# A change to a kernel

A Trainium2 kernel in raw Bass. Each change is traced through the code before it is run; then its result is given, and at the end why.

## The inputs

From the reference program:

~~~python
D_MODEL = 1024
BATCH = 1
SEQ = 256
DEPTH = 1
POOL_GROUPS = 4
POOL_WINDOWS = (2, 4, 8, 16)
POOL_GROUP_W = 128
POOL_W = POOL_GROUPS * POOL_GROUP_W
POOL_OUT_GROUP_W = D_MODEL // POOL_GROUPS
ATTN_HEADS = 16
HEAD_DIM = 64
ATTN_W = ATTN_HEADS * HEAD_DIM
Q_BLOCK = 128
N_BRANCH = 2
IN_W = POOL_W + 3 * ATTN_W + ATTN_HEADS + N_BRANCH * D_MODEL
PEER_HEADS = 8
N_KEYS = 128
N_EXPERTS = N_KEYS * N_KEYS
PEER_HALF = 128
PEER_KEY_DIM = 2 * PEER_HALF
PEER_TOPK = 16
TOK_CHUNK = 128
N_MOD = 6
EPS = 1e-6
NEG_INF = -1e30
DEPTH_2 = 2
N_A_LAYERS = DEPTH_2 // 2
N_B_LAYERS = DEPTH_2 - N_A_LAYERS
D_FF = 2816
RWKV_HEAD = 64
RWKV_HEADS = D_MODEL // RWKV_HEAD
LORA_DECAY = 64
LORA_AAA = 64
LORA_GATE = 160
RWKV_LN_EPS = 64e-5
N_SHIFT_MIX = 6
DIFF_HEAD = 64
DIFF_HEADS = D_MODEL // (2 * DIFF_HEAD)
DIFF_V_HEAD = 2 * DIFF_HEAD
NORM_EPS = 1e-6
SUBLN_EPS = 1e-5
_drawn_inputs = setup_inputs
def setup_inputs(seed=0):
    out = dict(first_inputs(seed))
    for name, value in second_inputs(seed + 1).items():
        if name != "x":
            out[name + "_2"] = value
    return out
def setup_inputs(seed=0):
    import zlib
    import numpy as np
    out = dict(_drawn_inputs(seed))
    spreads = {}
    factors = {'norm1_g': 3.675,
     'pool_scale': 4.824,
     'norm2_g': 8.656,
     'ffn_norm_2': 3.25,
     'mix_norm_2': 4.357,
     'rwkv_w1_2': 7.176,
     'rwkv_w2_2': 6.918,
     'rwkv_a0_2': 4.648,
     'rwkv_k_k_2': 64.0,
     'rwkv_k_a_2': 8.0,
     'rwkv_ln_g_2': 64.0,
     'rwkv_ln_b_2': 64.0,
     'kv_norm_2': 44.414,
     'k_norm_2': 52.389,
     'diff_q_norm_2': 64.0,
     'diff_subln_2': 64.0,
     'diff_lambda_2': 3.587}
    for name, (base, spread) in spreads.items():
        noise = np.random.default_rng([zlib.crc32(name.encode()), seed]).standard_normal(out[name].shape)
        drawn = base * np.exp(spread * noise) if base else spread * noise
        out[name] = __import__('jax').numpy.asarray(drawn.astype(out[name].dtype))
    for name, factor in factors.items():
        out[name] = (out[name] * factor).astype(out[name].dtype)
    return out
~~~

## The kernel

This version passes the check below. Parts that the changes do not touch are left out, as marked.

~~~python
import math
from contextlib import ExitStack
import concourse.bass as bass
from concourse import mybir
F32 = mybir.dt.float32
F32R = mybir.dt.float32r
U32 = mybir.dt.uint32
I32 = mybir.dt.int32
ALU = mybir.AluOpType
ACT = mybir.ActivationFunctionType
AXX = mybir.AxisListType.X
P = 128
# ... lines 13 to 15 left out
TT = T // P
WRING = 3
SLOTW = 2048
# ... lines 19 to 21 left out
HEADS, DH = 16, 64
# ... lines 23 to 32 left out
PHASES = [("mod", 24), ("w_in", 22), ("w_out", 4), ("query", 8), ("ffn0", 33), ("rkv", 12), ("rwkv_o", 4),
          ("ffn1", 33), ("kv", 8), ("ffn2", 33), ("diff_q", 4), ("diff_o", 4), ("ffn3", 33)]
BASE, NSLOTS = {}, 0
for _name, _count in PHASES:
    BASE[_name] = NSLOTS
    NSLOTS += _count
def projection_number(n):
    return n - 33 * sum(n >= BASE[f"ffn{f}"] + 33 for f in range(4))
VEC_A = ["mu0", "mu1", "mu2", "mu3", "mu4", "mu5", "ffn0", "ffn1", "ffn2", "ffn3", "mix0", "mix1",
         "norm1_g", "norm2_g", "pool_scale", "w0"]
VEC_B = ["a0", "k_k", "k_a", "r_k", "ln_g", "ln_b", "kv_norm"]
COL = {name: KT * i for i, name in enumerate(VEC_A + VEC_B)}
COL["k_norm"], COL["q_norm"], COL["subln"] = (KT * (len(VEC_A) + len(VEC_B)) + i for i in range(3))
NVEC_B = KT * len(VEC_B) + 3
NVEC = P + NVEC_B
class Order:
    def __init__(self, engine, done):
        self.engine, self.done, self.count = engine, done, 0
    def __call__(self, instruction):
        instruction.then_inc(self.done, 1)
        self.count += 1
# ... lines 54 to 60 stand in the diff
            return ctx.enter_context(nc.sbuf_tensor(name, shape, dt))
        sems = {}
        def S(name):
            if name not in sems:
                sems[name] = ctx.enter_context(nc.semaphore(name))
            return sems[name]
        w_raw = [sb(f"w_raw{i}", [P, SLOTW]) for i in range(WRING)]
        w_hi = [sb(f"w_hi{i}", [P, SLOTW], F32R) for i in range(WRING)]
        w_lo = [sb(f"w_lo{i}", [P, SLOTW], F32R) for i in range(WRING)]
        x = sb("x", [P, TT, D])
        hf = sb("hf", [P, KT, T])
        hh = sb("hh", [P, KT, T], F32R)
        hl = sb("hl", [P, KT, T], F32R)
        act_hi = sb("act_hi", [P, 512], F32R)
        act_lo = sb("act_lo", [P, 512], F32R)
        big = sb("big", [P, 8 * SLOTW])
        aux = sb("aux", [P, 6400])
        ident = sb("ident", [P, P])
        ones = sb("ones", [P, T])
# ... lines 80 to 87 left out
        w_f = sb("w_f", [P, KT, HEADS])
# ... lines 89 to 119 left out
        logf, cumf, negf, ftmp = (aux[0:HEADS, 4096 + i * T:4096 + (i + 1) * T] for i in range(4))
        att_s = big[:, 7 * SLOTW:7 * SLOTW + 2 * 384].rearrange("p (b n) -> p b n", b=2)
        att_pT = big[:, 7 * SLOTW + 768:7 * SLOTW + 2 * 768].rearrange("p (b n) -> p b n", b=2)
        b_f = small[0:HEADS, 64:65]
        att_stat = small[:, 96:96 + 8 * 2].rearrange("p (b n) -> p b n", b=2)
        def slot_source(n):
            for name, count in PHASES:
                if BASE[name] <= n < BASE[name] + count:
                    j = n - BASE[name]
                    break
            def columns(w, c0):
                return w.rearrange("(k p) c -> p k c", p=P)[:, :, c0:c0 + CW]
            if name == "mod":
                return columns(A["w_mod"][0], j * CW)
            if name == "w_in":
                starts = [512 + CW * i for i in range(12)] + [0, 256] + [3600 + CW * i for i in range(8)]
                return columns(A["w_in"][0], starts[j])
            if name == "w_out":
                return columns(A["w_out"][0], j * CW)
            if name == "query":
                return columns(A["peer_w_query"][0], j * CW)
            if name == "rkv":
                return columns(A["rwkv_w_rkv_2"][0, j // 4], (j % 4) * CW)
            if name == "rwkv_o":
                return columns(A["rwkv_w_o_2"][0], j * CW)
            if name == "kv":
                return columns(A["w_kv_2"], j * CW)
            if name == "diff_q":
                return columns(A["diff_w_q_2"][0], j * CW)
            return columns(A["diff_w_o_2"][0], j * CW)
# ... lines 150 to 156 left out
        def ffn_sp(sp, f):
            base = BASE[f"ffn{f}"]
            w_in = A["ffn_w_in_2"][f // 2, f % 2].rearrange("(k p) c -> p k c", p=P)
            w_out = A["ffn_w_out_2"][f // 2, f % 2].rearrange("(a p) d -> p a d", p=P)
# ... lines 161 to 164 left out
            def o(n, i, r):
                load_slot(sp, n, r, w_out[:, bass.ds(i * 2, 2), :])
            g(base, 0, base % WRING)
            u(base + 1, 0, (base + 1) % WRING)
            with sp.Fori(0, FTILES - 1) as i:
                n = i * 3 + (base + 2)
                g(n, i + 1, (base + 2) % WRING)
                u(n + 1, i + 1, (base + 3) % WRING)
                o(n + 2, i, (base + 4) % WRING)
            o(base + 32, FTILES - 1, (base + 32) % WRING)
        def split_hi(act, n, i, loaded):
            act.wait_ge(S(f"w_loaded{i}"), loaded)
            if not (isinstance(n, int) and n < WRING):
                act.wait_ge(S("slot_done"), n - (WRING - 1))
            act.activation(w_hi[i][:, :], w_raw[i][:, :], ACT.Copy).then_inc(S("w_hi"), 1)
        def split_lo(dve, n, i):
            dve.wait_ge(S("w_hi"), n + 1)
            dve.tensor_tensor(w_lo[i][:, :], w_raw[i][:, :], w_hi[i][:, :].bitcast(F32), ALU.subtract)\
               .then_inc(S("w_lo"), 1)
        class HiStream:
# ... lines 185 to 191 stand in the diff
        class LoStream:
# ... lines 193 to 199 stand in the diff
            number = projection_number(n)
            b = bank[number % 2]
            wh, wl = slot_view(w_hi[n % WRING]), slot_view(w_lo[n % WRING])
            pe.wait_ge(S("w_lo"), n + 1)
            if number >= 2:
                pe.wait_ge(S(f"proj_free{number % 2}"), number // 2)
            for part in range(1 if mode == "M" else 2):
                for k in range(KT):
                    for m, (wp, ap) in enumerate(((wh, hi), (wh, lo), (wl, hi))):
                        if mode == "F":
                            lhs, rhs = wp[:, k, part * P:(part + 1) * P], ap[:, k, :]
                        else:
                            lhs, rhs = ap[:, k, part * P:(part + 1) * P], wp[:, k, :]
                        mm = pe.matmul(b[:, part * CW:(part + 1) * CW], lhs, rhs, start=(k == 0 and m == 0),
                                       stop=(mode != "M" and k == KT - 1 and m == 2))
            if mode == "M":
                j = n - BASE["mod"]
                mm = pe.matmul(b[:, 0:CW], ones[0:1, 0:P], b_mod_row[:, j * CW:(j + 1) * CW], start=False, stop=True)
# ... lines 218 to 253 left out
                for k in (2 * kp, 2 * kp + 1):
                    src = bank[4 + kp][:, (k % 2) * T:(k % 2 + 1) * T]
                    if bias is None:
                        v = dve.tensor_scalar(hf[:, k, :], src, scale(k), None, ALU.mult)
                    else:
                        v = dve.tensor_scalar(hf[:, k, :], src, scale(k), bias(k), ALU.mult, ALU.add)
                v.then_inc(S("norm_hf"), 1)
            if n in SPLIT:
                for half in range(2):
                    dve.wait_ge(S("norm_hh"), 4 * SPLIT.index(n) + 2 * half + 2)
                    k0 = 4 * half
                    dve.tensor_tensor(hl[:, k0:k0 + 4, :], hf[:, k0:k0 + 4, :], hh[:, k0:k0 + 4, :].bitcast(F32),
                                      ALU.subtract).then_inc(S("act_split"), 1)
        SPLIT = [0, 1, 2, 4, 5, 6, 7, 8]
        XREADY = {1: 4, 2: 6, 3: 10, 4: 14, 5: 18, 6: 18, 7: 22, 8: 26}
        SPLITS = {}
        _total = 0
        for _step, _n in [("norm0", 2), ("y1", 1), ("norm1", 2), ("norm2", 2), ("mix_r", 1), ("mix_k", 1),
                          ("mix_v", 1), ("rwkv_y", 1), ("norm4", 2), ("norm5", 2), ("norm6", 2), ("norm7", 2),
# ... lines 273 to 282 stand in the diff
            norm_pe(pe, norm)
            pe.wait_ge(S("act_split"), SPLITS[f"norm{norm}"])
            def up(n, i, r, b, freed):
                pe.wait_ge(S("w_lo"), n + 1)
                if not (isinstance(i, int) and i + f == 0):
                    pe.wait_ge(S(freed), i + FTILES * f)
                wh, wl = slot_view(w_hi[r]), slot_view(w_lo[r])
                for part in range(2):
                    for k in range(KT):
                        for m, (wp, ap) in enumerate(((wh, hh), (wh, hl), (wl, hh))):
                            mm = pe.matmul(b[:, part * T:(part + 1) * T], wp[:, k, part * P:(part + 1) * P],
                                           ap[:, k, :], start=(k == 0 and m == 0), stop=(k == KT - 1 and m == 2))
                mm.then_inc(S("slot_done"), 1)
            def down(n, i, r, first, last):
                pe.wait_ge(S("w_lo"), n + 1)
                pe.wait_ge(S("ffn_act"), i + (FTILES * f + 1))
                wh = w_hi[r][:, :].rearrange("p (a d) -> p a d", a=2)
                wl = w_lo[r][:, :].rearrange("p (a d) -> p a d", a=2)
                for tt in range(TT):
# ... lines 302 to 320 left out
        def ffn_act(act, f, hi):
            base = BASE[f"ffn{f}"]
            norm_act(act, {0: 2, 1: 4, 2: 6, 3: 8}[f], hi)
            hi.upto(base + 1)
# ... lines 325 to 340 left out
            def split_static(n, j, i):
                hi.upto(n)
# ... lines 343 to 345 left out
            hi.upto(base + 2)
            silu(0, base)
            hi.upto(base + 3)
# ... lines 349 to 352 left out
            hi.next = base + 2 + 3 * (FTILES - 2) + 2
            step(FTILES - 2, split_static)
            hi.upto(base + 34)
        def ffn_dve(dve, f, lo):
            base = BASE[f"ffn{f}"]
            n_norm = {0: 2, 1: 4, 2: 6, 3: 8}[f]
            norm_dve(dve, n_norm, lambda k: col(f"ffn{f}", k))
            lo.upto(base + 1)
# ... lines 361 to 377 left out
            def split_static(n, j):
                lo.upto(n)
            def split_loop(n, j):
                split_lo(dve, n, (base + 2 + j) % WRING)
            lo.upto(base + 2)
            mult(0, base + 1)
            lo.upto(base + 3)
# ... lines 385 to 388 left out
            lo.next = base + 2 + 3 * (FTILES - 2) + 2
            step(FTILES - 2, split_static)
            lo.upto(base + 34)
# ... lines 392 to 401 left out
        def setup_act(act):
            def load(dst, src):
                act.dma_start(dst, src).then_inc(S("params"), 16)
            load(c_rows, rows(A["c"][0]))
            load(b_mod_row, A["b_mod"])
            load(x[:, :, :], A["x"][0].rearrange("(a p) d -> p a d", p=P))
            r = 0
            for src in ([A["rwkv_mu_2"].rearrange("a m (k p) -> (a m k) p", p=P),
                         A["ffn_norm_2"].rearrange("a m (k p) -> (a m k) p", p=P),
                         A["mix_norm_2"].rearrange("a (k p) -> (a k) p", p=P)]
                        + [rows(A[n][0]) for n in ("norm1_g", "norm2_g", "pool_scale", "rwkv_w0_2")]):
# ... lines 413 to 415 left out
            for src in ([rows(A[n][0]) for n in ("rwkv_a0_2", "rwkv_k_k_2", "rwkv_k_a_2")]
                        + [A["rwkv_r_k_2"][0].rearrange("(k a) d -> k (a d)", a=2)]
                        + [rows(A[n][0]) for n in ("rwkv_ln_g_2", "rwkv_ln_b_2")] + [rows(A["kv_norm_2"])]):
                load(vec_rows[r:r + KT, P:2 * P], src)
                r += KT
            head_gains = [A["k_norm_2"], A["diff_q_norm_2"][0]]
# ... lines 422 to 426 left out
            load(vec_rows[r:r + 1, P:2 * P], A["diff_subln_2"])
            load(w_f[:, :, :], A["w_in"][0].rearrange("(k p) c -> p k c", p=P)[:, :, 3584:3600])
            load(b_f, A["b_f"].rearrange("a h -> h a"))
            load(w_pool, A["w_pool"][0].rearrange("g c d -> c g d"))
# ... lines 431 to 467 left out
        def setup_dve(dve, lo):
# ... lines 469 to 481 left out
            for n in range(24):
                lo.upto(n + 2)
# ... lines 484 to 499 left out
        WIN = BASE["w_in"]
        Q0, K0, V0, U0, GA0, GB0 = WIN, WIN + 4, WIN + 8, WIN + 12, WIN + 14, WIN + 18
        def block1_pe(pe):
# ... lines 503 to 505 left out
            for k in range(KT):
                mm = pe.matmul(bank[2][0:HEADS, 0:T], w_f[:, k, :], hf[:, k, :], start=(k == 0), stop=(k == KT - 1))
# ... lines 508 to 520 left out
            def scores(h):
# ... lines 522 to 524 left out
                for qt in range(TT):
                    n_keys = P * (qt + 1)
                    o_ = bank[2 + h % 2][:, P * qt:P * qt + n_keys]
                    pick = ident[0:HEADS, h:h + 1]
                    pe.matmul(o_, qT[po:po + DH, k, qt * P:(qt + 1) * P], kT[po:po + DH, k, 0:n_keys],
                              start=True, stop=False)
                    pe.matmul(o_, cumf[:, qt * P:(qt + 1) * P], pick.to_broadcast([HEADS, n_keys]),
                              start=False, stop=False)
                    mm = pe.matmul(o_, pick.to_broadcast([HEADS, P]), negf[:, 0:n_keys], start=False, stop=True)
# ... lines 534 to 552 left out
            for h in range(HEADS + 2):
                if h < HEADS:
                    scores(h)
                if 1 <= h <= HEADS:
# ... lines 557 to 560 left out
            for n in range(BASE["w_out"], BASE["w_out"] + 4):
                project(pe, n, hh, hl, "T")
        def block1_act(act, hi):
# ... lines 564 to 572 left out
            for n in range(WIN, WIN + 22):
                hi.upto(n + 2)
# ... lines 575 to 594 left out
            for h in range(HEADS + 1):
                if h < HEADS:
# ... lines 597 to 599 left out
            act.wait_ge(S("att_out"), HEADS // 2)
            act.dma_start(keys_rows, A["peer_sub_keys"][0].rearrange("h i n c -> n (h i) c")).then_inc(S("keys"), 16)
            act.activation(hh[:, :, :], hf[:, :, :], ACT.Copy).then_inc(S("y1_hi"), 1)
            hi.upto(BASE["w_out"] + 5)
        def block1_dve(dve, lo, o):
            norm_dve(dve, 0, mod_gain(0), mod_shift(0))
            dve.wait_ge(S("forget_logits"), 1)
            dve.tensor_scalar(logf, bank[2][0:HEADS, 0:T], b_f, None, ALU.add).then_inc(S("forget_z"), 1)
# ... lines 608 to 612 left out
            dve.tensor_tensor_scan(cumf, ones[0:HEADS, :], logf, 0.0, ALU.mult, ALU.add).then_inc(S("cumf"), 1)
            dve.wait_ge(S("cumf"), 1)
            dve.tensor_scalar(negf, cumf, -1.0, None, ALU.mult).then_inc(S("cumf"), 1)
            for n in range(WIN, WIN + 22):
                lo.upto(n + 2)
                if K0 <= n < GA0:
# ... lines 619 to 622 left out
                    elif n < U0:
# ... lines 624 to 649 left out
                                          AXX, ALU.max, negate=True)
                v.then_inc(S("att_max"), 1)
            def normalise(h):
                dve.wait_ge(S("att_exp"), h + 1)
                o(dve.reciprocal(att_stat[:, h % 2, 4:6], att_stat[:, h % 2, 2:4]))
                o.wait()
                for qt in range(TT):
                    s = att_s[:, h % 2, P * qt:P * qt + P * (qt + 1)]
                    v = dve.tensor_scalar(s, s, att_stat[:, h % 2, 4 + qt:5 + qt], None, ALU.mult)
                v.then_inc(S("att_p"), 1)
            def gate(k):
                dve.wait_ge(S("att_pv"), 2 * k + 2)
                dve.tensor_tensor(hf[:, k, :], bank[6 + k % 2][:, 0:T], gb[:, k, :], ALU.mult).then_inc(S("att_gated"), 1)
                dve.wait_ge(S("att_gated"), k + 1)
                dve.tensor_tensor(hf[:, k, :], hf[:, k, :], ga[:, k, :], ALU.add).then_inc(S("att_out"), 1)
            for h in range(HEADS + 3):
                if h < HEADS:
                    mask_max(h)
                if 1 <= h <= HEADS:
# ... lines 669 to 675 stand in the diff
            residual(dve, lo, BASE["w_out"], gt1)
        def pool_windows(dve, o):
            win = big[:, 7 * SLOTW:8 * SLOTW].rearrange("p (b g t) -> p b g t", b=2, g=4)
            src = upool
            for b, free in ((projection_number(U0) % 2, projection_number(U0) // 2 + 1),
                            (projection_number(U0 + 1) % 2, projection_number(U0 + 1) // 2 + 1)):
                dve.wait_ge(S(f"proj_free{b}"), free)
            for level in range(4):
                shift, dst = 1 << level, win[:, level % 2, :, :]
                o(dve.tensor_tensor(dst[:, level:4, shift:T], src[:, level:4, shift:T], src[:, level:4, 0:T - shift],
                                    ALU.add))
                o(dve.tensor_copy(dst[:, level:4, 0:shift], src[:, level:4, 0:shift]))
                o.wait()
                src = dst
            for g, w in enumerate(POOL_WINDOWS):
                s = win[:, g % 2, g, :]
                dve.scalar_tensor_tensor(out=pooled[:, g, 16:T], in0=s[:, 16:T], scalar=1.0 / w, in1=upool[:, g, 16:T],
                                         op0=ALU.mult, op1=ALU.subtract)
                o(dve.tensor_tensor(s[:, 0:16], s[:, 0:16], inv_count[:, g, :], ALU.mult))
# ... lines 695 to 699 left out
        def residual(dve, lo, base, gate_bc=None):
            tmp = big[:, 0:2 * 512].rearrange("p (b a c) -> p b a c", b=2, a=TT)
            for j in range(4):
                lo.upto(base + j + 2)
# ... lines 704 to 715 left out
        QRY = BASE["query"]
# ... lines 717 to 721 left out
        query = big[:, 7 * SLOTW:7 * SLOTW + 1024].rearrange("p (b i t) -> p b i t", b=2, i=2)
# ... lines 723 to 739 left out
        PER = NPICK // RROWS
# ... lines 741 to 748 left out
        def peer_pe(pe):
# ... lines 750 to 765 left out
            def key_scores(h):
                pe.wait_ge(S("query"), h + 1)
                if h >= 2:
                    pe.wait_ge(S("key_scores_read"), h - 1)
                for tt in range(TT):
                    for i in range(2):
                        c = (tt * 2 + i) * P
                        mm = pe.matmul(bank[2 + h % 2][:, c:c + P], query[:, h % 2, i, tt * P:(tt + 1) * P],
# ... lines 774 to 788 left out
            for tt in range(TT):
                for s0, s1, mine in V_SHARES[tt]:
                    own = [s for s in range(RROWS) if s not in mine]
                    with pe.Fori(s0, s1) as it:
                        use = it + PER * (2 * tt + 1)
                        for i, s in enumerate(own):
                            pe.wait_ge(S(f"row{s}"), use * 16 + 16)
# ... lines 796 to 801 left out
        def peer_act(act, hi):
# ... lines 803 to 816 left out
            for h in range(PEER_HEADS + 1):
                if h < PEER_HEADS:
                    hi.upto(QRY + h + 2)
# ... lines 820 to 822 left out
                    act.activation(query[:, h % 2], b[:, :], ACT.Copy).then_inc(S("query"), 1)
                    act.wait_ge(S("query"), h + 1)
# ... lines 825 to 827 left out
            hi.upto(QRY + 9)
            for tt in range(TT):
# ... lines 830 to 835 left out
                for s0, s1, mine in V_SHARES[tt]:
                    own = [s for s in range(RROWS) if s not in mine]
                    with act.Fori(s0, s1) as it:
                        use = it + PER * (2 * tt + 1)
                        for s in own:
                            act.wait_ge(S(f"row_used{s}"), use)
                            act.activation(diag[:, s, :], ident[:, :], ACT.Copy,
                                           scale=dots[:, bass.ds(it * RROWS + (tt * P + s), 1)]).then_inc(S("diag"), 1)
                    if tt == 0 and s0 == 0:
                        gate_exp(act, 1)
            act.wait_ge(S("experts"), 2)
            act.dma_start(final_gain, A["final_g"].partition_broadcast(P)).then_inc(S("final_gain"), 16)
            for tt in range(TT):
                act.wait_ge(S("peer_x"), tt + 1)
                act.activation(v_acc[:, tt, :], x[:, tt, :], ACT.Square, accum_out=stat[:, 8 + tt:9 + tt])\
                   .then_inc(S("final_ss"), 1)
        def gate_exp(act, tt):
            act.wait_ge(S("gate_shifted"), tt + 1)
            act.activation(gates[:, tt, :], gates[:, tt, :], ACT.Exp).then_inc(S("gate_exp"), 1)
        def peer_pool(pool):
            norm_pool(pool, 1)
            ring = [s for s in range(RROWS)]
            def gather(table, tt, ph, it, half):
                use = it * 2 + (PER * ph + half)
                if not (isinstance(use, int) and use < 2):
                    for s in ring:
                        pool.wait_ge(S(f"row{s}"), use * 16 - 16)
# ... lines 863 to 870 stand in the diff
                                            bass.IndirectOffsetOnAxis(ap=staged[:, s:s + 1], axis=0))\
                        .then_inc(S(f"row{s}"), 16)
            for tt in range(TT):
                pool.wait_ge(S("experts"), tt + 1)
                for q, table in enumerate((A["peer_u"][0], A["peer_v"][0])):
                    ph, first = 2 * tt + q, 0
                    if ph == 0:
                        for half in range(2):
                            gather(table, tt, ph, 0, half)
                        first = 1
                    with pool.Fori(first, PER // 2) as it:
                        for half in range(2):
                            gather(table, tt, ph, it, half)
            pool.wait_ge(S("final_ss"), TT)
            pool.tensor_scalar(stat[:, 10:12], stat[:, 8:10], 1.0 / D, EPS, ALU.mult, ALU.add).then_inc(S("final_ms"), 1)
            pool.wait_ge(S("final_ms"), 1)
            pool.tensor_tensor(stat[:, 12:14], stat[:, 10:12], stat[:, 6:8], ALU.pow).then_inc(S("final_rstd"), 1)
        def top_experts(dve, o, tt):
            def top16(values, tops, indices):
# ... lines 890 to 939 left out
            dve.scalar_tensor_tensor(out=expert[:, tt * P:(tt + 1) * P], in0=sel_key[0], scalar=float(NKEYS),
                                     in1=sel_key[1], op0=ALU.mult, op1=ALU.add).then_inc(S("experts"), 1)
# ... lines 942 to 949 left out
        def peer_dve(dve, lo, o):
            norm_dve(dve, 1, mod_gain(1), mod_shift(1))
            lo.upto(QRY + 9)
# ... lines 953 to 958 left out
            for tt in range(TT):
                with dve.Fori(0, PER) as it:
                    use = it + PER * 2 * tt
                    for s in range(RROWS):
                        dve.wait_ge(S(f"row{s}"), use * 16 + 16)
# ... lines 964 to 973 left out
                for s0, s1, mine in V_SHARES[tt]:
                    if not mine:
                        continue
                    with dve.Fori(s0, s1) as it:
                        use = it + PER * (2 * tt + 1)
                        for i, s in enumerate(mine):
                            dve.wait_ge(S(f"row{s}"), use * 16 + 16)
                            dve.wait_ge(S(f"row_used{mine[i - 1]}"), use + min(i, 1))
# ... lines 982 to 1000 left out
        RKV = BASE["rkv"]
# ... lines 1002 to 1010 left out
        mid_w, mid_a = amask[0:LORA, 0:T], amask[LORA:2 * LORA, 0:T]
        mid_g = [big[:, SLOTW:SLOTW + T], big[0:LORA_G - P, SLOTW + T:SLOTW + 2 * T]]
        tile_mid = small[:, 128:144]
        y_stat, y_mean, bonus = small[:, 144:176], small[:, 176:208], small[:, 208:240]
        carry = small[:, 240:248]
        one_minus_ka = small[:, 248:256]
        flat = "p k t -> p (k t)"
        tok_bk = bigs(6)
        y_tok = hf[:, :, :].rearrange(flat)
        def head_groups(tile2048):
            return tile2048.rearrange("p (g c) -> p g c", c=DH)
        mats = [[aux[:, 512 * i:512 * (i + 1)] for i in range(7)],
                [aux[:, 3584 + 512 * i:3584 + 512 * (i + 1)] for i in range(5)]
                + [big[:, 2 * SLOTW + 512 * i:2 * SLOTW + 512 * (i + 1)] for i in range(2)]]
        vecs = [[big[:, 2 * SLOTW + 1024 + 256 * (2 * g + i):2 * SLOTW + 1024 + 256 * (2 * g + i + 1)] for i in range(2)]
                for g in range(2)]
        state = [aux[:, 6144:6400].rearrange("p (k c) -> p k c", c=DH), amask[:, 0:256].rearrange("p (k c) -> p k c", c=DH)]
        PAIRS = [(tt, qq) for tt in range(TT) for qq in range(2)]
        STAGES = 11
# ... lines 1030 to 1035 stand in the diff
            o = pool_order[0]
            for m in (low16, low_far, up16, up_strict, up_incl, head_ones[:, :], half_ones[:, :]):
                o(pool.memset(m, 1.0))
            o.wait()
            def keep(m, pattern, base, mult, op):
                o(pool.affine_select(out=m, in_=m, compare_op=op, fill=0.0, base=base, pattern=pattern,
                                     channel_multiplier=mult))
                o.wait()
            start, end = [[-16, 8], [0, 16]], [[16, 8], [0, 16]]
            keep(low16, start, 0, 1, ALU.is_ge)
            keep(low16, end, 15, -1, ALU.is_ge)
            keep(low16, [[-1, P]], 0, 1, ALU.is_gt)
            keep(low_far, start, -16, 1, ALU.is_ge)
            keep(up16, start, 0, 1, ALU.is_ge)
            keep(up16, end, 15, -1, ALU.is_ge)
            keep(up16, [[1, P]], 0, -1, ALU.is_gt)
            keep(up_strict, [[1, P]], 0, -1, ALU.is_gt)
            keep(up_incl, [[1, P]], 0, -1, ALU.is_ge)
            keep(head_ones[:, :], [[-DH, 2], [0, DH]], 0, 1, ALU.is_ge)
# ... lines 1055 to 1058 left out
        def lora_loads(act):
            act.wait_ge(S("x_ready"), XREADY[2])
            for dst, src in ((lw1, A["rwkv_w1_2"][0].rearrange("(k p) c -> p k c", p=P)),
                             (la1, A["rwkv_a1_2"][0].rearrange("(k p) c -> p k c", p=P)),
                             (lg1, A["rwkv_g1_2"][0].rearrange("(k p) c -> p k c", p=P)),
                             (lw2, A["rwkv_w2_2"][0]), (la2, A["rwkv_a2_2"][0]),
                             (lg2[0], A["rwkv_g2_2"][0, 0:P]), (lg2[1], A["rwkv_g2_2"][0, P:LORA_G])):
                act.dma_start(dst, src).then_inc(S("lora_w"), 16)
        def rwkv_pe(pe):
# ... lines 1068 to 1106 left out
            for tt in range(TT):
                for k in range(KT):
                    mm = pe.matmul(bank[2][:, tt * HEADS + 2 * k:tt * HEADS + 2 * k + 2],
# ... lines 1110 to 1123 left out
            for pr, (tt, qq) in enumerate(PAIRS):
                for st in range(STAGES):
                    for g in range(2):
                        wkv_stage(pe, pr, tt, qq, st, g)
            pe.wait_ge(S("mix_normed"), 1)
            pe.wait_ge(S("bonus_v"), 1)
            for kp in range(4):
                for b, src in ((4 + kp, y_tok), (kp, bigs(5))):
                    for k in (2 * kp, 2 * kp + 1):
                        for tt in range(TT):
                            mm = pe.transpose(bank[b][:, (k % 2) * T + tt * P:(k % 2) * T + (tt + 1) * P],
                                              src[:, tt * D + k * P:tt * D + (k + 1) * P], ident[:, :])
                mm.then_inc(S("mix_turned"), 1)
            pe.wait_ge(S("act_split"), SPLITS["rwkv_y"])
            for n in range(BASE["rwkv_o"], BASE["rwkv_o"] + 4):
                project(pe, n, hh, hl, "T")
        def wkv_stage(pe, pr, tt, qq, st, g):
            b = bank[4 * g:4 * g + 4]
            mD, mDt, mD2, mD2t, mT, mE, mK = mats[g]
# ... lines 1143 to 1149 stand in the diff
            for i in range(4):
                h, k = 8 * qq + 2 * i + g, 4 * qq + i
                ch = slice(g * DH, (g + 1) * DH)
                al, be, ka, rh = (t[ch, k, tok] for t in (kkT, aT, keyT, rT))
                v = vrw[:, tt, h * DH:(h + 1) * DH]
                s_in = state[qq][ch, i, :]
                c = slice(i * P, (i + 1) * P)
                d = slice(i * DH, (i + 1) * DH)
                def mul(bk, cols, lhsT, rhs, start=True, stop=True):
                    return pe.matmul(b[bk][:, cols], lhsT, rhs, start=start, stop=stop)
                if st == 0:
                    mul(0, c, al, be)
                    mul(1, c, be, al)
                    mm = mul(2, c, ka, al)
                elif st == 1:
                    mul(0, c, mDt[:, c], mD[:, c])
                    mm = mul(1, c, mD[:, c], mDt[:, c])
                elif st == 2:
                    mul(0, c, mD2t[:, c], mD2[:, c])
                    mul(1, c, mD2[:, c], mD2t[:, c])
                    mm = mul(2, c, mD2[:, c], mT[:, c])
                elif st == 3:
                    mul(0, c, mDt[:, c], mD[:, c])
                    mm = mul(1, c, mD[:, c], mT[:, c])
                elif st == 4:
                    mm = mul(0, c, mD2[:, c], mT[:, c])
                elif st == 5:
# ... lines 1177 to 1181 left out
                elif st == 6:
# ... lines 1183 to 1186 left out
                elif st == 7:
# ... lines 1188 to 1190 left out
                elif st == 8:
                    mm = mul(0, d, mDt[:, c], u[:, d])
                elif st == 9:
# ... lines 1194 to 1204 left out
        def wkv_act(act):
            for pr, (tt, qq) in enumerate(PAIRS):
                for st in ACT_STAGES:
                    for g in range(2):
# ... lines 1209 to 1211 left out
                        act.wait_ge(S("wkv_mm"), event(pr, st, g))
                        y_group = y_tok[:, tt * D + qq * 512:tt * D + (qq + 1) * 512]\
                            .rearrange("p (i g c) -> p i g c", g=2, c=DH)[:, :, g, :]
                        y_bank = b[0][:, 0:T].rearrange("p (i c) -> p i c", c=DH)
                        moves = {1: [(mD2, b[0][:, :])], 2: [(mD, b[0][:, :])], 3: [(mD2, b[0][:, :])],
                                 5: [(mD2t, b[0][:, :]), (xin, b[2][:, 0:T])], 6: [(mE, b[0][:, :]), (u, b[2][:, 0:T])],
                                 7: [(mD2, b[0][:, :])],
                                 10: [(y_group, y_bank)]}[st]
                        for dst, src in moves:
                            a = act.activation(dst, src, ACT.Copy)
                        a.then_inc(S("wkv_act"), 1)
        def wkv_dve(dve):
            def heads(m):
                return m.rearrange("p (h n) -> p h n", h=4)
            def each(mask):
                return mask.unsqueeze(1).to_broadcast([P, 4, P])
            for pr, (tt, qq) in enumerate(PAIRS):
                for st in range(STAGES):
                    for g in range(2):
                        b = [x_[:, :] for x_ in bank[4 * g:4 * g + 4]]
# ... lines 1232 to 1237 stand in the diff
                            dve.tensor_tensor(heads(mD), heads(b[0]), each(low16), ALU.mult)
                            dve.tensor_tensor(heads(mE), heads(b[0]), each(low_far), ALU.mult)
                            dve.tensor_tensor(heads(mK), heads(b[2]), each(up_strict), ALU.mult)
                            dve.wait_ge(S("wkv_dt"), 2 * pr + g + 1)
                            v = dve.tensor_tensor(heads(mT), heads(mDt), each(ident[:, :]), ALU.add)
                        elif st == 1:
                            v = dve.tensor_copy(mD2t, b[1])
                        elif st == 2:
                            dve.tensor_copy(mDt, b[1])
                            v = dve.tensor_tensor(mT, mT, b[2], ALU.add)
                        elif st == 3:
                            v = dve.tensor_tensor(mT, mT, b[1], ALU.add)
                        elif st == 4:
                            v = dve.tensor_tensor(mT, mT, b[0], ALU.add)
                        elif st == 5:
                            v = dve.tensor_copy(mD, b[1])
                        elif st == 6:
                            dve.tensor_copy(mDt, b[1])
                            v = dve.tensor_tensor(heads(mK), heads(b[3]), each(up_incl), ALU.mult)
                        elif st == 7:
                            dve.tensor_tensor(heads(mD2t), heads(b[3]), each(up_incl), ALU.mult)
# ... lines 1259 to 1270 stand in the diff
            for m in range(3):
                act.wait_ge(S("mixed"), m + 1)
                act.wait_ge(S("slot_done"), RKV + 4 * m)
                act.activation(hh[:, :, :], mixed[m % 2], ACT.Copy).then_inc(S("mix_hi"), 1)
                for n in range(RKV + 4 * m, RKV + 4 * m + 4):
                    hi.upto(n + 2)
                    if m < 2:
                        b, free = evac_ready(act, n)
                        j = 2 * (n - RKV - 4 * m)
                        act.activation((rT, keyT)[m][:, j:j + 2, :], b[:, :], ACT.Copy).then_inc(free, 1)
            act.wait_ge(S("lora_mid"), 1)
            act.activation(mid_w, bank[2][0:LORA, 0:T], ACT.Tanh).then_inc(S("lora_act"), 1)
            act.wait_ge(S("lora_mid"), 2)
            act.activation(mid_a, bank[3][LORA:2 * LORA, 0:T], ACT.Copy).then_inc(S("lora_act"), 1)
            act.wait_ge(S("lora_mid"), 3)
            act.activation(mid_g[0], bank[6][:, 0:T], ACT.Sigmoid)
            act.activation(mid_g[1], bank[7][0:LORA_G - P, 0:T], ACT.Sigmoid).then_inc(S("lora_act"), 1)
            for q in range(12):
# ... lines 1289 to 1320 left out
            wkv_act(act)
# ... lines 1322 to 1332 left out
            hi.upto(BASE["rwkv_o"] + 5)
        def rwkv_dve(dve, lo, o):
# ... lines 1335 to 1356 left out
            for m in range(3):
                mix(m + 1)
                for n in range(RKV + 4 * m, RKV + 4 * m + 4):
                    lo.upto(n + 2)
# ... lines 1361 to 1387 left out
            dve.tensor_copy(bonus, bank[2][:, 0:2 * HEADS]).then_inc(S("bonus_read"), 1)
# ... lines 1389 to 1393 left out
                                         ALU.mult, ALU.add))
            o(dve.tensor_tensor(aT, aT, kkT, ALU.mult))
            o.wait()
            tiles = sums.rearrange("p (j t) -> p j t", t=P)
            o(dve.tensor_copy(tile_mid.unsqueeze(2), tiles[:, :, P // 2 - 1:P // 2]))
            o.wait()
            o(dve.tensor_tensor(tiles, tiles, tile_mid.unsqueeze(2).to_broadcast([P, KT * TT, P]), ALU.subtract))
            o.wait()
            o(dve.tensor_tensor(sig_flat, sums, sig_flat, ALU.subtract))
            o(dve.tensor_tensor(carry.unsqueeze(2), tiles.rearrange("p (k a) t -> p k a t", a=TT)[:, :, 0, P - 1:P],
                                tile_mid.rearrange("p (k a) -> p k a", a=TT)[:, :, 1:2], ALU.add))
            o.wait()
            dve.sem_inc(S("decay_sums"), 1)
            dve.wait_ge(S("decays"), 1)
            dve.tensor_tensor(keyT, keyT, scratch, ALU.mult).then_inc(S("wkv_in"), 1)
            dve.tensor_tensor(aT, aT, scratch, ALU.mult).then_inc(S("wkv_in"), 1)
            dve.wait_ge(S("decays"), 2)
            dve.tensor_tensor(rT, rT, hf[:, :, :], ALU.mult).then_inc(S("wkv_in"), 1)
            dve.wait_ge(S("decays"), 3)
            dve.scalar_tensor_tensor(out=kkT, in0=kkT, scalar=-1.0, in1=sig, op0=ALU.mult, op1=ALU.mult)\
               .then_inc(S("wkv_in"), 1)
            wkv_dve(dve)
            v3 = head_groups(bigs(5))
            dve.tensor_tensor(v3, v3, bonus.unsqueeze(2).to_broadcast([P, 2 * HEADS, DH]), ALU.mult)\
               .then_inc(S("bonus_v"), 1)
            dve.wait_ge(S("wkv_act"), act_event(3, 10, 1))
            y3 = head_groups(y_tok)
            o(dve.tensor_reduce(y_stat, y3, AXX, ALU.add))
            o.wait()
            o(dve.tensor_scalar(y_mean, y_stat, 1.0 / DH, None, ALU.mult))
            o.wait()
            dve.tensor_tensor(y3, y3, y_mean.unsqueeze(2).to_broadcast([P, 2 * HEADS, DH]), ALU.subtract)\
               .then_inc(S("y_centred"), 1)
            dve.wait_ge(S("y_square"), 1)
            dve.tensor_reduce(y_stat, head_groups(bigs(2)), AXX, ALU.add).then_inc(S("y_ss"), 1)
            dve.wait_ge(S("y_rstd"), 1)
            dve.tensor_tensor(y3, y3, y_stat.unsqueeze(2).to_broadcast([P, 2 * HEADS, DH]), ALU.mult)\
               .then_inc(S("mix_normed"), 1)
            for kp in range(4):
                dve.wait_ge(S("y_affine"), kp + 1)
                part = scratch[:, 2 * kp:2 * kp + 2, :]
                o(dve.tensor_tensor(part, part, bank[kp][:, :].rearrange("p (a t) -> p a t", a=2), ALU.add))
                o.wait()
                dve.tensor_tensor(part, part, gate_fm[:, 2 * kp:2 * kp + 2, :], ALU.mult).then_inc(S("mix_scaled"), 1)
            dve.wait_ge(S("mix_out_hi"), 1)
            dve.tensor_tensor(hl[:, :, :], scratch, hh[:, :, :].bitcast(F32), ALU.subtract).then_inc(S("act_split"), 1)
            residual(dve, lo, BASE["rwkv_o"])
        def rwkv_pool(pool):
# ... lines 1442 to 1449 left out
        KV, DQ = BASE["kv"], BASE["diff_q"]
# ... lines 1451 to 1484 left out
        def kv_act(act, hi):
            norm_act(act, 5, hi)
            for j in range(8):
                hi.upto(KV + j + 2)
# ... lines 1489 to 1494 left out
        def kv_dve(dve, lo, o):
            norm_dve(dve, 5, lambda k: col("kv_norm", k))
            for j in range(8):
                lo.upto(KV + j + 2)
# ... lines 1499 to 1537 left out
        def diff_pe(pe):
# ... lines 1539 to 1587 left out
            for n in range(BASE["diff_o"], BASE["diff_o"] + 4):
                project(pe, n, hh, hl, "T")
        def diff_act(act, hi):
            act.wait_ge(S("x_ready"), XREADY[4])
            act.dma_start(lam_rows, A["diff_lambda_2"].rearrange("o (a b) c -> o a b c", a=2)).then_inc(S("lam_loaded"), 16)
# ... lines 1593 to 1595 left out
            for j in range(4):
                hi.upto(DQ + j + 2)
# ... lines 1598 to 1601 left out
            hi.upto(DQ + 6)
# ... lines 1603 to 1635 left out
            hi.upto(BASE["diff_o"] + 5)
        def diff_dve(dve, lo, o):
# ... lines 1638 to 1647 left out
            for j in range(4):
                lo.upto(DQ + j + 2)
# ... lines 1650 to 1652 left out
            lo.upto(DQ + 6)
# ... lines 1654 to 1682 left out
            for h in range(DIFF_HEADS + 1):
                if h < DIFF_HEADS:
                    mask_max(h)
                if h >= 1:
                    combine(h - 1)
            dve.wait_ge(S("o_rstd"), 1)
            o3 = bigs(7).rearrange("p (g c) -> p g c", c=2 * DH)
            dve.tensor_tensor(o3, o3, o_rstd.unsqueeze(2).to_broadcast([P, TT * DIFF_HEADS, 2 * DH]), ALU.mult)\
               .then_inc(S("mix_normed"), 1)
            for kp in range(4):
                dve.wait_ge(S("mix_turned"), kp + 5)
                dve.tensor_scalar(hf[:, 2 * kp:2 * kp + 2, :], bank[4 + kp][:, :].rearrange("p (a t) -> p a t", a=2),
                                  subln_gain, None, ALU.mult).then_inc(S("mix_scaled"), 1)
            dve.wait_ge(S("mix_out_hi"), 5)
            dve.tensor_tensor(hl[:, :, :], hf[:, :, :], hh[:, :, :].bitcast(F32), ALU.subtract)\
               .then_inc(S("act_split"), 1)
            residual(dve, lo, BASE["diff_o"])
        block = ctx.enter_context(nc.Block())
# ... lines 1701 to 1708 stand in the diff
                    for n in range(BASE[name], BASE[name] + count):
                        load_slot(sp, n, n % WRING, slot_source(n))
            sp.wait_ge(S("x_ready"), 30)
            sp.dma_start(out[0].rearrange("(a p) d -> p a d", p=P), x[:, :, :]).then_inc(S("stored"), 16)
            sp.wait_ge(S("stored"), 16)
        @block.gpsimd
        def _(pool):
            setup_pool(pool)
            norm_pool(pool, 0)
            masks_pool(pool)
            peer_pool(pool)
            norm_pool(pool, 2)
            rwkv_pool(pool)
            norm_pool(pool, 4)
            norm_pool(pool, 5)
            distance_pool(pool)
            norm_pool(pool, 6)
            diff_pool(pool)
            norm_pool(pool, 8)
        @block.scalar
        def _(act):
            hi = HiStream(act)
            setup_act(act)
            hi.upto(1)
            for n in range(24):
                hi.upto(n + 2)
# ... lines 1735 to 1769 left out
_INS = ["x", "c", "w_mod", "b_mod", "norm1_g", "w_in", "b_f", "w_pool", "pool_scale", "w_out", "norm2_g", "peer_w_query",
# ... lines 1771 to 1775 left out
def kernel(**inputs):
# ... lines 1777 to 1786 left out
    build_program(nc, aps, out)
    return run_bass_kernel_spmd(nc, [arrays], core_ids=[0]).results[0]["out"]
~~~

## The check

Each version is built for the chip and then run in the instruction-level simulator with its race detector on. The run must end, and the outputs must be finite and agree with the reference within bounds. A version can fail by a data race, a semaphore race, a deadlock, NaN or inf, wrong values, a read of memory that it has not written, or a refusal by the build. The simulator fills memory that was never written with NaN and refuses most reads of bytes that still belong to an earlier tile. The race detector takes semaphore waits and drains, with what follows from them, as order. Queue order serves between TensorE's matmuls and transposes, except in the row-tile case below; on another engine it does not order a compute instruction's write after an earlier compute instruction's read, whatever the distance. It also counts as data races, when nothing orders them, two engines on one PSUM bank and 32-partition quadrant, reads included; two matmuls from different row tiles of one tiling mode into one bank and quadrant; and two Pool instructions in which different Q7 cores both read or both write the same 16 partitions, the cores being counted from each operand's start partition. A wait on an engine's compute instruction covers its earlier compute instructions. Most reads of SBUF or PSUM bytes last written under another tensor's name are refused, padding included.

## Change 1, to the kernel above

~~~diff
--- before.py
+++ after.py
@@ -54,7 +54,7 @@
     def wait(self):
         if self.count:
             self.engine.wait_ge(self.done, self.count)
-def build_program(nc, A, out, upto=99):
+def build_program(nc, A, out):
     ctx = ExitStack()
     with ctx:
         def sb(name, shape, dt=F32):
@@ -185,7 +185,7 @@
             def __init__(self, act):
                 self.act, self.next = act, 0
             def upto(self, n):
-                while self.next <= min(n, LAST):
+                while self.next <= min(n, NSLOTS - 1):
                     m = self.next
                     split_hi(self.act, m, m % WRING, 16 * (m // WRING + 1))
                     self.next += 1
@@ -193,7 +193,7 @@
             def __init__(self, dve):
                 self.dve, self.next = dve, 0
             def upto(self, n):
-                while self.next <= min(n, LAST):
+                while self.next <= min(n, NSLOTS - 1):
                     split_lo(self.dve, self.next, self.next % WRING)
                     self.next += 1
         def project(pe, n, hi, lo, mode):
@@ -273,10 +273,6 @@
                           ("diff_y", 1), ("norm8", 2)]:
             _total += _n
             SPLITS[_step] = _total
-        LAST = NSLOTS - 1
-        for lim, name in ((1, "w_out"), (2, "query"), (3, "ffn0"), (4, "rwkv_o"), (5, "ffn1"), (6, "kv"), (7, "ffn2")):
-            if upto == lim:
-                LAST = BASE[name] + dict(PHASES)[name] - 1
         def ffn_pe(pe, f):
             base = BASE[f"ffn{f}"]
             norm = {0: 2, 1: 4, 2: 6, 3: 8}[f]
@@ -669,7 +665,6 @@
                     normalise(h - 1)
                 if h >= 3 and h % 2 == 1:
                     gate((h - 3) // 2)
-            gate(HEADS // 2 - 1) if HEADS % 2 else None
             dve.wait_ge(S("y1_hi"), 1)
             dve.tensor_tensor(hl[:, :, :], hf[:, :, :], hh[:, :, :].bitcast(F32), ALU.subtract)\
                .then_inc(S("act_split"), 1)
@@ -863,8 +858,10 @@
                 staged = stage[:, half * RROWS:(half + 1) * RROWS]
                 pool.tensor_copy(staged, expert[:, bass.ds(it * 2 * RROWS + (tt * P + half * RROWS), RROWS)])\
                     .then_inc(S("staged"), 1)
-                pool.wait_ge(S("staged"), use + 1)
                 for s in ring:
+                    pool.wait_ge(S("experts"), tt + 1)
+                    if s == 0:
+                        pool.wait_ge(S("staged"), use + 1)
                     if not (isinstance(use, int) and use < 1):
                         pool.wait_ge(S(f"row_used{s}"), use)
                     pool.indirect_dma_start(ring_rows[s], None, table,
@@ -1030,6 +1027,8 @@
         ACT_STAGES = [1, 2, 3, 5, 6, 7, 10]
         def event(pr, st, g):
             return (pr * STAGES + st) * 2 + g + 1
+        def dve_event(pr, st, g):
+            return event(pr, st, g) - 2 * max(0, pr - 2)
         def act_event(pr, st, g):
             return (pr * len(ACT_STAGES) + ACT_STAGES.index(st)) * 2 + g + 1
         def masks_pool(pool):
@@ -1143,7 +1142,8 @@
             xin, u = vecs[g]
             if st > 0 or pr > 0:
                 prev = (pr, st - 1) if st else (pr - 1, STAGES - 1)
-                pe.wait_ge(S("wkv_dve"), event(*prev, g))
+                if not (prev[1] == STAGES - 1 and prev[0] >= 2):
+                    pe.wait_ge(S("wkv_dve"), dve_event(*prev, g))
                 if prev[1] in ACT_STAGES:
                     pe.wait_ge(S("wkv_act"), act_event(*prev, g))
             tok = slice(tt * P, (tt + 1) * P)
@@ -1232,6 +1232,8 @@
                         mD, mDt, mD2, mD2t, mT, mE, mK = mats[g]
                         xin, u = vecs[g]
                         ch = slice(g * DH, (g + 1) * DH)
+                        if st == STAGES - 1 and tt == TT - 1:
+                            continue
                         dve.wait_ge(S("wkv_mm"), event(pr, st, g))
                         if st == 0:
                             dve.tensor_tensor(heads(mDt), heads(b[1]), each(up16), ALU.mult).then_inc(S("wkv_dt"), 1)
@@ -1259,12 +1261,10 @@
                             v = dve.tensor_tensor(u, u, b[1][:, 0:T], ALU.add)
                         elif st in (8, 9):
                             v = dve.tensor_tensor(u, u, b[0][:, 0:T], ALU.add)
-                        elif tt == 0:
+                        else:
                             carried = carry[ch, 4 * qq:4 * qq + 4].unsqueeze(2).to_broadcast([DH, 4, DH])
                             v = dve.tensor_tensor(state[qq][ch, :, :], b[1][ch, 0:T].rearrange("p (i c) -> p i c", c=DH),
                                                   carried, ALU.mult)
-                        else:
-                            v = dve.memset(u[:, 0:1], 0.0)
                         v.then_inc(S("wkv_dve"), 1)
         def rwkv_act(act, hi):
             norm_act(act, 3, hi)
@@ -1701,8 +1701,6 @@
         @block.sync
         def _(sp):
             for name, count in PHASES:
-                if BASE[name] > LAST:
-                    break
                 if name.startswith("ffn"):
                     ffn_sp(sp, int(name[3]))
                 else:
~~~

### Trace

1. The hunks in order.
 - `build_program` loses `upto=99`; both streams bound by `NSLOTS - 1`; the `LAST` loop and the `if BASE[name] > LAST: break` in the sync block go.
 - The line `gate(HEADS // 2 - 1) if HEADS % 2 else None` goes.
 - In `gather`, the `staged` wait moves inside the loop over `ring`, and an `experts` wait is added for each row.
 - `dve_event` is new: it subtracts `2 * max(0, pr - 2)`.
 - `wkv_stage` skips the `wkv_dve` wait when the previous stage is the last one of pair 2 or later, and otherwise uses `dve_event`.
 - `wkv_dve` takes `continue` at `st == STAGES - 1 and tt == TT - 1`, before its `wkv_mm` wait; the dummy `memset` of `u` goes and `elif tt == 0` becomes `else`.

2. The `upto` removal. With the default 99 no `lim` matched, so `LAST` was `NSLOTS - 1`. The bound is the same number, and the `break` could never be taken. The `gate` line had `HEADS = 16`, so `HEADS % 2` is 0 and it emitted nothing. Both are dead code.

3. The gather. Can the descriptor source `staged` be read before it is copied? For `s == 0` the order on the Pool queue is: wait `experts >= tt + 1`, wait `staged >= use + 1`, then the DMA of row 0. Later rows come after that wait on the same queue. First trip: `use = 0`, wait 1 after one increment. For `tt = 1` the `experts` wait is for 2, already met before the loop by `pool.wait_ge(S("experts"), tt + 1)`. The increments of `experts` come from DVE alone, in `tt` order. The added waits are redundant, and the `row_used` waits remain as they were.

4. The semaphore counts of `wkv_dve`. `PAIRS` is (0,0), (0,1), (1,0), (1,1), and `STAGES = 11`. The skip drops stage 10 of pairs 2 and 3, two increments each.
 - Pair 0, stage 0, g 0: event 1, `dve_event` 1.
 - Pair 2, stage 9, g 1: event (22+9)*2+2 = 64; nothing was dropped before it, and `dve_event` gives 64.
 - Pair 3, stage 0, g 0: event 33*2+1 = 67; two increments dropped, so the real count is 65, and `dve_event` gives 65.
 - Pair 3, stage 9, g 1: event 86, `dve_event` 84; the real total is 88 - 4 = 84.
 No wait of `wkv_stage` exceeds what is posted. At pair 3, stage 0, `prev = (2, 10)` and the wait is skipped, which avoids waiting on an increment that no longer exists.

5. Does PE at pair 3, stage 0 overwrite a bank that DVE is still reading? It writes banks 0, 1 and 2 of its group. The last DVE read of bank 0 in pair 2 is stage 9, `v = dve.tensor_tensor(u, u, b[0][:, 0:T], ALU.add)`. PE stage 10 of pair 2 waited for `dve_event(2, 9, g)`, which covers that read and everything earlier on DVE. ACT reads bank 0 at stage 10, and the retained `wkv_act` wait with `act_event(2, 10, g)` covers it. Closed.

6. Does DVE at pair 3, stage 0 overwrite `mats` still read by PE at pair 2, stage 10? DVE first waits `wkv_mm >= event(3, 0, g)`, and a wait on a PE instruction covers the earlier PE ones. Closed for `mD`, `mDt`, `mE`, `mK` and `mT`.

7. The same `continue` at pair 3 has no following stage. Which order did the skipped `dve.wait_ge(S("wkv_mm"), event(pr, st, g))` supply after the loop? Before the change DVE waited for event(3, 10, 0) = 87 and event(3, 10, 1) = 88. Now the last DVE wait of `wkv_dve` is event(3, 9, 1) = 86, which covers PE only through stage 9.
 The code printed directly after `wkv_dve(dve)` is `v3 = head_groups(bigs(5))`, then `dve.tensor_tensor(v3, v3, bonus...)`, which writes all of `bigs(5)` in place. Only after it comes `dve.wait_ge(S("wkv_act"), act_event(3, 10, 1))`. That wait would imply that PE stage 10 is done, but it stands below the write.

8. Does PE read `bigs(5)` in stage 10? `v = vrw[:, tt, h * DH:(h + 1) * DH]` is the value operand of every stage. The definition of `vrw` is in left-out lines 1002 to 1010. The printed lines still point to it: the in-place product is named `v3`, is grouped as 32 heads of 64 (the `tt`, `h` layout of `vrw`), is multiplied by `bonus` and posts `bonus_v`; value and bonus have no other place in the printed code.
 The stage 10 body is in left-out lines 1194 to 1204, so its use of `v` has to be inferred. ACT copies the output from bank 0, columns 0:256, after stage 10. DVE consumes those columns of bank 0 at stages 8 and 9 as corrections to `u`, so the output sum starts afresh in stage 10. `mK` is rewritten at stage 6 as the inclusive mask of `b[3]`, likely the key-receptance product, whose partner in the output is `v`. Stage 8 has one matmul, with `u`, and stage 9's bank 0 goes to `u`, so the `mK` times `v` product belongs to the group that stage 10 finishes.

9. Does anything else order the two? PE stage 10 for g 1 starts after `wkv_dve >= 84`, which is DVE's own stage 9 increment, the instruction just before the `v3` product in the DVE queue. Both are released together: PE reads token tile 1 of `vrw` while DVE multiplies the whole tile. For g 0 PE waits for 83 and DVE does not wait for its completion either. `bonus_v` is posted after the write and is read by PE later, so it orders nothing backwards. The Trainium skill's overview says that engines run in parallel and synchronise only through semaphores; no semaphore stands here.

10. Do the later steps suffer as well? `y3` is written after the `wkv_act` wait, which follows PE stage 10, so `y_tok` is safe. The `memset` of `u` had no consumer in the printed lines, so its loss alone does no harm.

11. Weighing. The counts, the banks between pairs and the gather waits close. The unordered pair is the PE stage 10 read of `vrw` in pair 3 against the in-place write of `bigs(5)`. It is present on every schedule, and a race detector should report it before any value comparison. Wrong values would be the secondary effect. The remaining doubt is the aliasing and stage body in unprinted lines. The forecast is a data race.

Verdict before the run: it fails with a data race (chance of passing: 7 in 100).

### Result

The version failed with a data race.

~~~text
RaceCondition: Single-core race (core 0)
WRITE(big) without proper synchronization with prior op READ(big) which is PE instruction #5829, but this WRITE is only synchronized with PE instructions through #5827.
Prior Instruction I-10095 :  PE Matmult out=[dt.float32@bank0_set:[[512, 128], [1, 64]]] in=[dt.float32@big_set+11776:[[16384, 128], [1, 64]], dt.float32@aux_set+1536:[[6400, 128], [1, 128]]] start_tensor_calc=False stop_tensor_calc=False tile_size=(128, 128) tile_position=(0, 0) 
Current Instruction I-4342 : DVE TensorTensor out=[dt.float32@big_set+10240:[[16384, 128], [1, 2048]]] in=[dt.float32@big_set+10240:[[16384, 128], [1, 2048]], dt.float32@small_set+208:[[256, 128], [1, 32], [0, 64]]] op=AluOpType.mult  update:S[bonus_v]++1
~~~

## Trying a fix

Steps 7 to 9 found it: I-4342 is the `v3` product (10240 to 12287); I-10095, #5829, reads 11776, `v` for `tt` 1, head 8, against `mD2t` (aux 1536), where step 8 guessed `mK`. DVE knows PE through #5827; a `wkv_mm` wait for 88 is missing.

~~~diff
--- before.py
+++ after.py
@@ -1414,4 +1414,5 @@
                .then_inc(S("wkv_in"), 1)
             wkv_dve(dve)
+            dve.wait_ge(S("wkv_mm"), event(len(PAIRS) - 1, STAGES - 1, 1))
             v3 = head_groups(bigs(5))
             dve.tensor_tensor(v3, v3, bonus.unsqueeze(2).to_broadcast([P, 2 * HEADS, DH]), ALU.mult)\
~~~

The count is (3 * 11 + 10) * 2 + 1 + 1 = 88, the last post of `wkv_mm`, which ACT already waits for, so it is reached. PE stage 10 needs only `wkv_dve` 83 and 84, both posted before the new wait, so no cycle arises. `dve_event` and the dropped dummy stages stay. The remaining risk is a second fault in left-out lines that still relied on a skipped stage 10 wait; the printed pairs all close. Chance of passing: 92 in 100.

The patched version passed the check.

The run confirms the cure on the simulator; the patched version was not run on a chip. The wait covers the `v` reads of both groups. It puts back the final wait of pair 3 that the `continue` had dropped, so PE stage 10 no longer overlaps the product. That PE stage 10 "needs only `wkv_dve` 83 and 84" rests partly on left-out lines 1194 to 1204. The gather hunk was not tested alone.

## Why change 1 failed

A wait that stands beside a useless result may also protect what follows the loop. Before the change, the wait of pair 3, stage 10 for `wkv_mm`, in front of the dummy `memset`, kept the in-place product behind PE's last reads of `v`; the `wkv_act` wait stood too low to do so.

On a chip the hazard is real: the Trainium skill's overview says the engines run in parallel and only semaphores order them. How often values would go wrong was not run.

The trace in hindsight. The forecast was right. Steps 7 and 9 decided it. Step 8 rested on left-out lines, both for `vrw` being `bigs(5)` and for stage 10 reading `v`; the message bears out both.

One inference of step 8 is corrected: "the `mK` times `v` product belongs to the group that stage 10 finishes". The named matmul pairs `v` with `mD2t`; `mK` of group 0 would start at 512*6 = 3072. Nor is `v` "the value operand of every stage": it is assigned in each, but the printed stages 0 to 4 and 8 do not use it. The conclusion that stage 10 reads `v` holds. The counts 64, 65, 67, 84, 86 and 88 recompute correctly.

To carry over. When a change drops a step because its result is unused, list the waits that go with it, and check each later access that such a wait had ordered, and that no other wait orders, against the other engine's accesses that the wait had covered.
